# A change to a kernel

A Trainium2 kernel in Tile. Each change is traced through the code before it is run; then its result is given, and at the end why.

## The reference

~~~python
import jax, jax.numpy as jnp
from jax import lax
import numpy as np
D_MODEL = 1024
BATCH = 1
SEQ = 1024
DEPTH = 2
FOX_HEADS = 8
FOX_HEAD_DIM = 64
FOX_WIDTH = FOX_HEADS * FOX_HEAD_DIM
RET_HEADS = 4
RET_HEAD_DIM = 128
RET_WIDTH = RET_HEADS * RET_HEAD_DIM
MIX_WIDTH = FOX_WIDTH + RET_WIDTH
IN_COLS = 3 * FOX_WIDTH + FOX_HEADS + 4 * RET_WIDTH
D_FF = 4 * D_MODEL
Q_BLOCK = 128
RET_CHUNK = 128
ROPE_BASE = 10000.0
LN_EPS = 1e-5
GN_EPS = 1e-5
DEEPNORM_ALPHA = (2 * DEPTH) ** 0.25
DEEPNORM_BETA = (8 * DEPTH) ** -0.25
kernel_name = "fox_retention_hybrid_deepnorm"
SPLITS = [FOX_WIDTH, 2 * FOX_WIDTH, 3 * FOX_WIDTH, 3 * FOX_WIDTH + FOX_HEADS,
          3 * FOX_WIDTH + FOX_HEADS + RET_WIDTH, 3 * FOX_WIDTH + FOX_HEADS + 2 * RET_WIDTH,
          3 * FOX_WIDTH + FOX_HEADS + 3 * RET_WIDTH]
def layernorm(x, g, b):
    xf = x.astype(jnp.float32)
    mu = jnp.mean(xf, axis=-1, keepdims=True)
    var = jnp.mean(jnp.square(xf - mu), axis=-1, keepdims=True)
    y = (xf - mu) * lax.rsqrt(var + LN_EPS)
    return (y * g + b).astype(x.dtype)
def rotary(x):
    s, d = x.shape[1], x.shape[-1]
    half = d // 2
    inv_freq = ROPE_BASE ** (-jnp.arange(half, dtype=jnp.float32) / half)
    ang = jnp.arange(s, dtype=jnp.float32)[:, None] * inv_freq[None, :]
    cos = jnp.cos(ang)[None, :, None, :]
    sin = jnp.sin(ang)[None, :, None, :]
    x1, x2 = x[..., :half].astype(jnp.float32), x[..., half:].astype(jnp.float32)
    return jnp.concatenate([x1 * cos - x2 * sin, x1 * sin + x2 * cos], axis=-1).astype(x.dtype)
def fox_attention(q, k, v, log_f):
    b, s, h, d = q.shape
    n_blocks = s // Q_BLOCK
    scale = d ** -0.5
    c = jnp.cumsum(log_f.astype(jnp.float32), axis=1).transpose(0, 2, 1)
    qb = q.reshape(b, n_blocks, Q_BLOCK, h, d).transpose(1, 0, 2, 3, 4)
    cb = c.reshape(b, h, n_blocks, Q_BLOCK).transpose(2, 0, 1, 3)
    key_pos = jnp.arange(s)
    def block(args):
        i, q_i, c_i = args
        scores = jnp.einsum('bqhd,bkhd->bhqk', q_i, k).astype(jnp.float32) * scale
        bias = c_i[..., :, None] - c[..., None, :]
        q_pos = i * Q_BLOCK + jnp.arange(Q_BLOCK)
        causal = key_pos[None, :] <= q_pos[:, None]
        logits = jnp.where(causal, scores + bias, -jnp.inf)
        p = jax.nn.softmax(logits, axis=-1)
        return jnp.einsum('bhqk,bkhd->bqhd', p.astype(v.dtype), v)
    out = lax.map(block, (jnp.arange(n_blocks), qb, cb))
    return out.transpose(1, 0, 2, 3, 4).reshape(b, s, h * d)
def retention_chunkwise(q, k, v, gamma):
    b, s, h, dk = q.shape
    dv = v.shape[-1]
    n_chunks = s // RET_CHUNK
    log_g = jnp.log(gamma)
    idx = jnp.arange(RET_CHUNK, dtype=jnp.float32)
    diff = idx[:, None] - idx[None, :]
    decay_mask = jnp.where(diff >= 0,
                           jnp.exp(log_g[:, None, None] * jnp.maximum(diff, 0.0)), 0.0)
    xi = jnp.exp(log_g[:, None] * (idx + 1.0))[..., None]
    zeta = jnp.exp(log_g[:, None] * (RET_CHUNK - 1.0 - idx))[..., None]
    chunk_decay = jnp.exp(log_g * RET_CHUNK)[:, None, None]
    def to_chunks(t):
        return t.reshape(b, n_chunks, RET_CHUNK, h, t.shape[-1]).transpose(1, 0, 3, 2, 4)
    def step(state, inp):
        q_i, k_i, v_i = inp
        inner = jnp.einsum('bhqd,bhkd->bhqk', q_i, k_i) * decay_mask
        o = (jnp.einsum('bhqk,bhkv->bhqv', inner, v_i)
             + jnp.einsum('bhqd,bhdv->bhqv', q_i * xi, state))
        state = chunk_decay * state + jnp.einsum('bhkd,bhkv->bhdv', k_i * zeta, v_i)
        return state, o
    state0 = jnp.zeros((b, h, dk, dv), jnp.float32)
    _, out = lax.scan(step, state0, (to_chunks(q), to_chunks(k), to_chunks(v)))
    return out.transpose(1, 0, 3, 2, 4).reshape(b, s, h, dv)
def head_groupnorm(x, g):
    xf = x.astype(jnp.float32)
    mu = jnp.mean(xf, axis=-1, keepdims=True)
    var = jnp.mean(jnp.square(xf - mu), axis=-1, keepdims=True)
    return ((xf - mu) * lax.rsqrt(var + GN_EPS) * g).astype(x.dtype)
def hybrid_layer(x, w_in, w_out, w_ff1, w_ff2, ln1_g, ln1_b, ln2_g, ln2_b, b_forget, ret_gn_g, gamma):
    b, s, _ = x.shape
    proj = jnp.einsum('bsd,dc->bsc', x, w_in)
    fq, fk, fv, f_logit, rq, rk, rv, rg = jnp.split(proj, SPLITS, axis=-1)
    fshape = (b, s, FOX_HEADS, FOX_HEAD_DIM)
    log_f = jax.nn.log_sigmoid((f_logit + b_forget).astype(jnp.float32))
    fox_out = fox_attention(fq.reshape(fshape), fk.reshape(fshape), fv.reshape(fshape), log_f)
    rshape = (b, s, RET_HEADS, RET_HEAD_DIM)
    q_r = rotary(rq.reshape(rshape))
    k_r = rotary(rk.reshape(rshape)) * (RET_HEAD_DIM ** -0.5)
    ret = retention_chunkwise(q_r, k_r, rv.reshape(rshape), gamma)
    ret = head_groupnorm(ret, ret_gn_g).reshape(b, s, RET_WIDTH).astype(x.dtype)
    ret_out = jax.nn.silu(rg) * ret
    mixed = jnp.concatenate([fox_out.astype(x.dtype), ret_out], axis=-1)
    mix = jnp.einsum('bsc,cd->bsd', mixed, w_out)
    x = layernorm(DEEPNORM_ALPHA * x + mix, ln1_g, ln1_b)
    hid = jnp.square(jax.nn.relu(jnp.einsum('bsd,df->bsf', x, w_ff1)))
    ff = jnp.einsum('bsf,fd->bsd', hid, w_ff2)
    return layernorm(DEEPNORM_ALPHA * x + ff, ln2_g, ln2_b)
def setup_inputs(seed: int = 0) -> dict:
    key = jax.random.key(seed)
    ks = jax.random.split(key, 12)
    f32 = jnp.float32
    x = jax.random.normal(ks[0], (BATCH, SEQ, D_MODEL), f32)
    w_in = jax.random.normal(ks[1], (DEPTH, D_MODEL, IN_COLS), f32) * D_MODEL ** -0.5
    col = jnp.arange(IN_COLS)
    is_value = (((col >= SPLITS[1]) & (col < SPLITS[2]))
                | ((col >= SPLITS[5]) & (col < SPLITS[6])))
    w_in = w_in * jnp.where(is_value, DEEPNORM_BETA, 1.0).astype(f32)
    w_out = jax.random.normal(ks[2], (DEPTH, MIX_WIDTH, D_MODEL), f32) * (MIX_WIDTH ** -0.5 * DEEPNORM_BETA)
    w_ff1 = jax.random.normal(ks[3], (DEPTH, D_MODEL, D_FF), f32) * (D_MODEL ** -0.5 * DEEPNORM_BETA)
    w_ff2 = jax.random.normal(ks[4], (DEPTH, D_FF, D_MODEL), f32) * (D_FF ** -0.5 * DEEPNORM_BETA)
    ln1_g = 1.0 + 0.02 * jax.random.normal(ks[5], (DEPTH, D_MODEL), f32)
    ln1_b = 0.02 * jax.random.normal(ks[6], (DEPTH, D_MODEL), f32)
    ln2_g = 1.0 + 0.02 * jax.random.normal(ks[7], (DEPTH, D_MODEL), f32)
    ln2_b = 0.02 * jax.random.normal(ks[8], (DEPTH, D_MODEL), f32)
    b_forget = jax.random.uniform(ks[9], (DEPTH, FOX_HEADS), f32, 1.0, 5.0)
    ret_gn_g = 1.0 + 0.02 * jax.random.normal(ks[10], (DEPTH, RET_HEADS, RET_HEAD_DIM), f32)
    return {"x": x, "w_in": w_in, "w_out": w_out, "w_ff1": w_ff1, "w_ff2": w_ff2,
            "ln1_g": ln1_g, "ln1_b": ln1_b, "ln2_g": ln2_g, "ln2_b": ln2_b,
            "b_forget": b_forget, "ret_gn_g": ret_gn_g}
def reference(x, w_in, w_out, w_ff1, w_ff2, ln1_g, ln1_b, ln2_g, ln2_b, b_forget, ret_gn_g):
    gamma = 1.0 - jnp.exp2(-5.0 - jnp.arange(RET_HEADS, dtype=jnp.float32))
    for layer in range(DEPTH):
        x = hybrid_layer(x, w_in[layer], w_out[layer], w_ff1[layer], w_ff2[layer],
                         ln1_g[layer], ln1_b[layer], ln2_g[layer], ln2_b[layer],
                         b_forget[layer], ret_gn_g[layer], gamma)
    return x
_drawn_inputs = setup_inputs
def setup_inputs(seed=0):
    import zlib
    import numpy as np
    out = dict(_drawn_inputs(seed))
    spreads = {}
    factors = {'ret_gn_g': 8.0}
    for name, (base, spread) in spreads.items():
        noise = np.random.default_rng([zlib.crc32(name.encode()), seed]).standard_normal(out[name].shape)
        drawn = base * np.exp(spread * noise) if base else spread * noise
        out[name] = __import__('jax').numpy.asarray(drawn.astype(out[name].dtype))
    for name, factor in factors.items():
        out[name] = (out[name] * factor).astype(out[name].dtype)
    return out
~~~

## The kernel

This version passes the check below. Parts that the changes do not touch are left out, as marked.

~~~python
from contextlib import ExitStack
import numpy as np
import concourse.bass as bass
import concourse.tile as tile
from concourse import mybir
from concourse._compat import with_exitstack
F32 = mybir.dt.float32
F32R = mybir.dt.float32r
BF16 = mybir.dt.bfloat16
AF = mybir.ActivationFunctionType
ALU = mybir.AluOpType
PSUM = bass.MemoryType.PSUM
DRAM = bass.MemoryType.DRAM
P = 128
S = 1024
D = 1024
L = 2
FH, FD = 8, 64
RH, RD = 4, 128
NT = S // P
C_FQ, C_FK, C_FV = 0, 512, 1024
C_RQ, C_RK, C_RV, C_RG = 1544, 2056, 2568, 3080
ALPHA = (2 * L) ** 0.25
EPS = 1e-5
# ... lines 25 to 34 stand in the diff
    ang = np.arange(S, dtype=np.float32)[:, None] * inv.astype(np.float32)[None, :]
    rope = np.stack([np.cos(ang), np.sin(ang)], axis=1).astype(np.float32)
    eye = np.eye(P, dtype=np.float32)
    j, i = np.meshgrid(np.arange(P), np.arange(P), indexing="ij")
    keep = (j <= i).astype(np.float32)
# ... lines 40 to 49 left out
def hybrid_trunk(ctx: ExitStack, tc, x, w_in, w_out, w_ff1, w_ff2, ln1_g, ln1_b, ln2_g, ln2_b,
                 b_forget, ret_gn_g, cst_d, rope_d, out):
    nc = tc.nc
    A, V, G, PE, SP = nc.scalar, nc.vector, nc.gpsimd, nc.tensor, nc.sync
    cp = ctx.enter_context(tc.tile_pool(name="cp", bufs=1))
    act = ctx.enter_context(tc.tile_pool(name="act", bufs=ACT_SLOTS))
    wp = ctx.enter_context(tc.tile_pool(name="wp", bufs=RING))
    dp = ctx.enter_context(tc.tile_pool(name="dp", bufs=1, space=DRAM))
    ps_mm = ctx.enter_context(tc.tile_pool(name="psmm", bufs=2, space=PSUM))
    ps_qk = ctx.enter_context(tc.tile_pool(name="psqk", bufs=2, space=PSUM))
    ps_tr = ctx.enter_context(tc.tile_pool(name="pstr", bufs=2, space=PSUM))
    ps_pv = ctx.enter_context(tc.tile_pool(name="pspv", bufs=2, space=PSUM))
    cst = cp.tile([P, 576], F32, tag="cst", name="cst")
    SP.dma_start(cst, cst_d)
    ident = cst[:, 0:128]
    keep2 = cst[:, 128:384]
    gq = cst[:, 512:544]
    gk = cst[:, 544:576]
    ibf = cp.tile([P, P], BF16, tag="ibf", name="ibf")
    V.tensor_copy(ibf, ident)
    mbf = cp.tile([P, P], BF16, tag="mbf", name="mbf")
# ... lines 71 to 77 stand in the diff
    v_d = dp.tile([S, FH, 2, FD], F32R, tag="v_d", name="v_d")
    c_d = dp.tile([FH, S], F32, tag="c_d", name="c_d")
    r_d = dp.tile([S, RH * RD], F32, tag="r_d", name="r_d")
    x_d = dp.tile([S, D], F32, tag="x_d", name="x_d")
    uid = [0]
    def nm(s):
        uid[0] += 1
        return f"{s}_{uid[0]}"
    rot = [0]
    def bank():
        rot[0] += 1
# ... lines 89 to 94 stand in the diff
            V.tensor_tensor(lo, src, hi.bitcast(F32), op=ALU.subtract)
        else:
            A.mul(hi, src, scale)
            V.scalar_tensor_tensor(lo, src, scale, hi.bitcast(F32), op0=ALU.mult, op1=ALU.subtract)
    specs, order = {}, []
    def spec(key, ap):
        specs[key] = ap
        order.append(key)
    for l in range(L):
        wi = w_in[l].rearrange("(k p) c -> p k c", p=P)
        wo = w_out[l].rearrange("(k p) c -> p k c", p=P)
        w1 = w_ff1[l].rearrange("(k p) c -> p k c", p=P)
# ... lines 107 to 111 left out
        for r in range(2):
            for name, c0 in (("rq", C_RQ), ("rk", C_RK), ("rg", C_RG), ("rv", C_RV)):
                block((name, r), c0 + 256 * r, 256)
        for p in range(FH // 2):
            for name, c0 in (("fq", C_FQ), ("fk", C_FK)):
                spec((l, name, p), wi[:, :, c0 + 128 * p : c0 + 128 * p + 128])
# ... lines 118 to 130 stand in the diff
        key = order[emitted[0]]
        emitted[0] += 1
        src = specs[key]
        _, kk, cc = src.shape
        st = wp.tile([P, kk, cc], F32, tag="wst", name=nm("wst"), bufs=2)
        SP.dma_start(st, src)
        hi = wp.tile([P, kk, cc], F32R, tag="whi", name=nm("whi"))
        lo = wp.tile([P, kk, cc], F32R, tag="wlo", name=nm("wlo"))
        split(hi, lo, st)
        loaded[key] = (hi, lo)
    def weight(*key):
        while emitted[0] < min(len(order), place[key] + 1 + AHEAD):
            load_next()
        return loaded.pop(key)
    def mm3(ps, lhs, rhs, ks, first=True, last=True):
        n = len(ks)
        for i, k in enumerate(ks):
            for j, (a, b) in enumerate(((1, 0), (0, 1), (0, 0))):
                PE.matmul(ps, lhs(a, k), rhs(b, k), start=first and i == 0 and j == 0,
                          stop=last and i == n - 1 and j == 2)
# ... lines 151 to 154 left out
        def tile(self, part, g, h):
            key = (part, g, h)
            if key not in self.t:
                self.t[key] = self.pool.tile([P, 4, 512], F32R, tag=self.tag, name=nm(self.tag))
            return self.t[key]
        def at(self, part, k, t0, n):
            t = self.t[(part, k // 4, t0 // 512)]
            return t[:, k % 4, t0 % 512 : t0 % 512 + n]
    def transpose_in(dst, src, tt, groups=2):
        for g in range(groups):
            tr = ps_tr.tile([P, 4, P], F32, tag="tr", name=nm("tr"))
            for j in range(4):
                PE.transpose(tr[:, j, :], src[:, (4 * g + j) * P : (4 * g + j + 1) * P], ident)
            o = (tt % 4) * P
            split(dst.tile(0, g, tt // 4)[:, :, o : o + P], dst.tile(1, g, tt // 4)[:, :, o : o + P], tr)
    def rstd_of(pool, mv, n):
        sd = pool.tile([P, n], F32, tag="sd", name=nm("sd"), bufs=2)
        G.tensor_scalar(sd, mv[:, :, 1], EPS, 1.0, op0=ALU.add, op1=ALU.mult)
        rs = pool.tile([P, n], F32, tag="rs", name=nm("rs"), bufs=2)
        G.tensor_tensor(rs, sd, half[:, 0:n], op=ALU.pow)
# ... lines 175 to 205 stand in the diff
        z = pool.tile([P, NT, FH], F32, tag="z", name=nm("z"), bufs=1)
        for tt in range(NT):
            ps = bank()
            mm3(ps[:, 0:264], lambda a, k: xT.at(a, k, tt * P, P), lambda b, k: wv[k // 4][b][:, k % 4, :], range(8))
            store(ps[:, 0:256], tt, 1, 4)
            V.tensor_tensor(z[:, tt, :], ps[:, 256:264], bf, op=ALU.add)
        return z
    def forget_sums(z, pool):
# ... lines 214 to 217 left out
        na, e, u, d, ru, ln, sp = (t(s) for s in ("f_na", "f_e", "f_u", "f_d", "f_ru", "f_ln", "f_sp"))
        V.scalar_tensor_tensor(na, zf, -1.0, zf, op0=ALU.mult, op1=ALU.min)
        A.activation(e, na, AF.Exp)
        V.tensor_scalar(u, e, 1.0, None, op0=ALU.add)
        V.scalar_tensor_tensor(d, u, -1.0, e, op0=ALU.add, op1=ALU.subtract)
        V.reciprocal(ru, u)
        A.activation(ln, u, AF.Ln)
        V.tensor_tensor(d, d, ru, op=ALU.mult)
# ... lines 226 to 239 stand in the diff
            for tp in range(NT // 2):
                ps = bank()
                for j in range(2):
# ... lines 243 to 250 stand in the diff
                rb = pool.tile([P, 2, 2, 2, 64], F32, tag="rb", name=nm("rb"), bufs=2)
                for j in range(2):
                    tt = 2 * tp + j
                    for h in range(2):
                        sc = gt[:, tt * RH + 2 * r + h : tt * RH + 2 * r + h + 1]
                        for o, tab in ((ra, cos), (rb, sin)):
                            V.scalar_tensor_tensor(o[:, j, h], p4[:, j, h], sc,
                                                   tab[:, tt, :].unsqueeze(1).broadcast_to([P, 2, 64]),
                                                   op0=ALU.mult, op1=ALU.mult)
                nat = pool.tile([P, 2, 2, 2, 64], F32, tag="n" + name, name=nm("n" + name), bufs=4 if natural is not None else 2)
                for j in range(2):
                    G.tensor_tensor(nat[:, j, :, 0, :], ra[:, j, :, 0, :], rb[:, j, :, 1, :], op=ALU.subtract)
# ... lines 263 to 275 stand in the diff
        kT = rotate("rk", gk, kn)
        gates = []
        for tp, ps in project("rg"):
            gt = pool.tile([P, 2, 256], F32, tag="gt", name=nm("gt"), bufs=4)
            A.activation(gt.rearrange("p a b -> p (a b)"), ps, AF.Silu)
# ... lines 281 to 327 stand in the diff
                ps = ps_mm.tile([P, 512], F32, tag="mm", name=nm("mm"))
# ... lines 329 to 339 stand in the diff
            t = pool.tile([P, RH * RD], F32, tag="rl", name=nm("rl"), bufs=1)
# ... lines 341 to 350 stand in the diff
            for part in range(2):
                kt = pool.tile([P, S], F32R, tag=f"ks{part}", name=nm("ks"), bufs=2)
# ... lines 353 to 421 stand in the diff
            cos = pool.tile([P, NT, 64], F32, tag="cos", name=nm("cos"))
# ... lines 423 to 467 stand in the diff
            if c < 4:
                return mix[c][:, part, t0 : t0 + n]
            return mr.at(part, c - 4, t0, n)
        with tc.tile_pool(name=f"p3_{l}", bufs=1) as pool:
            acc = []
            for tp in range(NT // 2):
                if tp == 0:
                    a = pool.tile([P, 2, D], F32, tag="acc", name=nm("acc"))
# ... lines 476 to 480 left out
            lg = pool.tile([P, D], F32, tag="lg", name=nm("lg"))
            lb = pool.tile([P, D], F32, tag="lb", name=nm("lb"))
# ... lines 483 to 488 left out
                        x1T.t[(part, g, hf)] = pool.tile([P, 4, 512], F32R, tag="x1T", name=nm("x1T"), bufs=8)
            stats = pool.tile([P, NT, 2, 6], F32, tag="stats", name=nm("stats"))
            for dq in range(4):
                w = {g: weight(l, "wo", dq, g) for g in (1, 0)}
                for tp in range(NT // 2):
# ... lines 494 to 497 left out
                    zz = acc[tp][:, :, 256 * dq : 256 * dq + 256]
                    V.scalar_tensor_tensor(zz, zz, ALPHA, ps.rearrange("p (j n) -> p j n", j=2), op0=ALU.mult, op1=ALU.add)
                    if dq % 2 == 1:
                        for j in range(2):
                            V.bn_stats(stats[:, 2 * tp + j, dq // 2, :], acc[tp][:, j, 512 * (dq // 2) : 512 * (dq // 2) + 512])
# ... lines 503 to 555 stand in the diff
        layer(l, xT, nxt)
        xT = nxt
_INS = ['x', 'w_in', 'w_out', 'w_ff1', 'w_ff2', 'ln1_g', 'ln1_b', 'ln2_g', 'ln2_b', 'b_forget', 'ret_gn_g']
def kernel(**inputs):
# ... lines 560 to 563 left out
    def put(name, a):
        arrays[name] = a
        args.append(nc.dram_tensor(name, a.shape, mybir.dt.from_np(a.dtype), kind="ExternalInput").ap())
# ... lines 567 to 572 left out
    args.append(nc.dram_tensor("out_0_dram", (S, D), F32, kind="ExternalOutput").ap())
# ... lines 574 to 577 left out
~~~

## The check

Each version is built for the chip and then run in the instruction-level simulator with its race detector on. The run must end, and the outputs must be finite and agree with the reference within bounds. A version can fail by a data race, a semaphore race, a deadlock, NaN or inf, wrong values, a read of memory that it has not written, or a refusal by the build. The simulator fills memory that was never written with NaN and refuses most reads of bytes that still belong to an earlier tile. Tile gives a tile its slot at its first write; tiles of one tag take their slots in the order in which the code first writes them, while other ready work may be reordered; a deadlock over slots is found when the kernel is built. The race detector takes semaphore waits and drains, with what follows from them, as order. Queue order serves between TensorE's matmuls and transposes, except in the row-tile case below; on another engine it does not order a compute instruction's write after an earlier compute instruction's read, whatever the distance. It also counts as data races, when nothing orders them, two engines on one PSUM bank and 32-partition quadrant, reads included; two matmuls from different row tiles of one tiling mode into one bank and quadrant; and two Pool instructions in which different Q7 cores both read or both write the same 16 partitions, the cores being counted from each operand's start partition. A wait on an engine's compute instruction covers its earlier compute instructions. Most reads of SBUF or PSUM bytes last written under another tensor's name are refused, padding included.

## Change 1, to the kernel above

~~~diff
--- before.py
+++ after.py
@@ -25,10 +25,20 @@
 NEG = -1.0e30
 BIG = 3.0e38
 NM = 32
-CH = 2
+CHUNKS = [[2 * c, 2 * c + 1] for c in range(14)] + [[28, 29, 30, 31]]
+CUT1 = 0
+CUT2 = 0
+CUT_FROM = 5
+LN_LAG = 1
+TR_LAG = 2
 ACT_SLOTS = 11
 RING = 4
 AHEAD = 2
+SC_BUFS = 4
+PT_BUFS = 3
+DEPTH = 1
+LAG = 2
+FILL = (16, 16, 16, 16, 16, 16, 8, 8)
 def _consts():
     half = RD // 2
     inv = np.float32(10000.0) ** (-np.arange(half, dtype=np.float32) / np.float32(half))
@@ -71,7 +81,7 @@
     V.tensor_copy(mbf, cst[:, 384:512])
     half = cp.tile([P, 2], F32, tag="half", name="half")
     V.memset(half, -0.5)
-    ones = cp.tile([FH, S], F32, tag="ones", name="ones")
+    ones = cp.tile([FH, 512], F32, tag="ones", name="ones")
     V.memset(ones, 1.0)
     q_d = dp.tile([FH, 2, FD, S], F32R, tag="q_d", name="q_d")
     k_d = dp.tile([FH, 2, FD, S], F32R, tag="k_d", name="k_d")
@@ -89,6 +99,22 @@
         if rot[0] % 2:
             return ps_mm.tile([P, 512], F32, tag="mm", name=nm("mm"))
         return ps_qk.tile([P, 512], F32, tag="qk", name=nm("qk"))
+    waiting = []
+    def defer(n, fn):
+        waiting.append([n, fn])
+    def tick():
+        now = []
+        for it in waiting:
+            it[0] -= 1
+            if it[0] <= 0:
+                now.append(it)
+        for it in now:
+            waiting.remove(it)
+        for it in now:
+            it[1]()
+    def settle():
+        while waiting:
+            tick()
     def split(hi, lo, src, scale=1.0):
         if scale == 1.0:
             A.copy(hi, src)
@@ -118,13 +144,12 @@
         for dq in range(4):
             for g in (1, 0):
                 spec((l, "wo", dq, g), wo[:, 4 * g : 4 * g + 4, 256 * dq : 256 * dq + 256])
-        for c in range(NM // CH + 1):
-            if c < NM // CH:
-                for m in range(CH * c, CH * c + CH):
+        for i, c in enumerate(CHUNKS):
+            for cc in CHUNKS[0:2] if i == 0 else CHUNKS[i + 1 : i + 2]:
+                for m in cc:
                     spec((l, "w1", m), w1[:, :, P * m : P * m + P])
-            if c > 0:
-                for m in range(CH * (c - 1), CH * c):
-                    spec((l, "w2", m), w_ff2[l][P * m : P * m + P, :].unsqueeze(1))
+            for m in c:
+                spec((l, "w2", m), w_ff2[l][P * m : P * m + P, :].unsqueeze(1))
     place = {k: n for n, k in enumerate(order)}
     loaded, emitted = {}, [0]
     def load_next():
@@ -175,31 +200,35 @@
         nb = pool.tile([P, n], F32, tag="nb", name=nm("nb"), bufs=2)
         V.scalar_tensor_tensor(nb, mv[:, :, 0], -1.0, rs, op0=ALU.mult, op1=ALU.mult)
         return rs, nb
-    def layernorm(pool, z, st, g, b):
+    def layernorm(pool, z, st, g, b, cut=0):
         mv = pool.tile([P, 1, 2], F32, tag="mv", name=nm("mv"), bufs=2)
         V.bn_aggr(mv[:, 0, :], st)
         rs, nb = rstd_of(pool, mv, 1)
         A.activation(z, z, AF.Identity, bias=nb, scale=rs)
         V.tensor_tensor(z, z, g, op=ALU.mult)
-        V.tensor_tensor(z[:, 0:512], z[:, 0:512], b[:, 0:512], op=ALU.add)
-        G.tensor_tensor(z[:, 512:1024], z[:, 512:1024], b[:, 512:1024], op=ALU.add)
+        if cut:
+            V.tensor_tensor(z[:, 0:cut], z[:, 0:cut], b[:, 0:cut], op=ALU.add)
+        G.tensor_tensor(z[:, cut:D], z[:, cut:D], b[:, cut:D], op=ALU.add)
     def rows(ap, n):
         return ap.partition_broadcast(n)
-    def project_values(l, xT, pool):
+    def project_values(l, xT, pool, prepare):
         wv = [weight(l, "va", g) for g in range(2)]
         def store(ps, t0, nt, h0):
             vt = pool.tile([P, nt, 4, 2, FD], F32R, tag="vt", name=nm("vt"), bufs=2)
-            src = ps.rearrange("p (t h d) -> p t h d", t=nt, h=4)
-            split(vt[:, :, :, 0, :], vt[:, :, :, 1, :], src)
+            src = ps.rearrange("p (a b d) -> p a b d", b=2, d=FD)
+            v4 = vt.rearrange("p t (a b) s d -> p (t a) (b s) d", b=2)
+            split(v4[:, :, 0:4:3, :], v4[:, :, 1:3, :], src)
             dst = v_d[t0 * P : (t0 + nt) * P, h0 : h0 + 4, :, :]
             SP.dma_start(dst.rearrange("(t p) h s d -> p t (h s d)", p=P).bitcast(F32),
                          vt.rearrange("p t h s d -> p t (h s d)").bitcast(F32))
         for tp in range(NT // 2):
+            prepare(tp + 1)
             ps = bank()
             for j in range(2):
                 mm3(ps[:, 256 * j : 256 * j + 256], lambda a, k: xT.at(a, k, (2 * tp + j) * P, P),
                     lambda b, k: wv[k // 4][b][:, k % 4, :], range(8))
             store(ps, 2 * tp, 2, 0)
+            tick()
         wv = [weight(l, "vb", g) for g in range(2)]
         bf = pool.tile([P, FH], F32, tag="bf", name=nm("bf"), bufs=1)
         SP.dma_start(bf, rows(b_forget[l], P))
@@ -226,14 +255,16 @@
         V.tensor_tensor(ln, ln, d, op=ALU.subtract)
         V.scalar_tensor_tensor(sp, zf, 0.0, ln, op0=ALU.min, op1=ALU.subtract)
         sums = pool.tile([FH, S], F32, tag="f_c", name=nm("f_c"), bufs=1)
-        for g in range(2):
-            tr = ps_tr.tile([FH, 512], F32, tag="tr", name=nm("tr"))
-            for j in range(4):
-                tt = 4 * g + j
-                PE.transpose(tr[:, j * P : (j + 1) * P], sp[:, tt * FH : (tt + 1) * FH], ident)
-            V.tensor_tensor_scan(sums[:, 512 * g : 512 * g + 512], ones[:, 0:512], tr,
-                                 0.0 if g == 0 else sums[:, 511:512], op0=ALU.mult, op1=ALU.subtract)
-        SP.dma_start(c_d, sums)
+        def finish():
+            for g in range(2):
+                tr = ps_tr.tile([FH, 512], F32, tag="tr", name=nm("tr"))
+                for j in range(4):
+                    tt = 4 * g + j
+                    PE.transpose(tr[:, j * P : (j + 1) * P], sp[:, tt * FH : (tt + 1) * FH], ident)
+                V.tensor_tensor_scan(sums[:, 512 * g : 512 * g + 512], ones, tr,
+                                     0.0 if g == 0 else sums[:, 511:512], op0=ALU.mult, op1=ALU.subtract)
+            SP.dma_start(c_d, sums)
+        defer(2, finish)
     def retention(l, r, xT, pool, cos, sin, gn):
         def project(name):
             w = [weight(l, (name, r), g) for g in range(2)]
@@ -243,8 +274,17 @@
                     mm3(ps[:, 256 * j : 256 * j + 256], lambda a, k: xT.at(a, k, (2 * tp + j) * P, P),
                         lambda b, k: w[k // 4][b][:, k % 4, :], range(8))
                 yield tp, ps
+                tick()
         def rotate(name, gt, natural):
             trans = []
+            def turn(nat):
+                tr = ps_tr.tile([P, 2, 2, P], F32, tag="tr", name=nm("tr"))
+                for h in range(2):
+                    for j in range(2):
+                        PE.transpose(tr[:, h, j, :], nat[:, j, h].rearrange("p a d -> p (a d)"), ident)
+                tq = pool.tile([P, 2, 2, P], F32, tag="t" + name, name=nm("t" + name), bufs=4)
+                A.copy(tq, tr)
+                trans.append(tq)
             for tp, ps in project(name):
                 p4 = ps.rearrange("p (t h a d) -> p t h a d", t=2, h=2, a=2)
                 ra = pool.tile([P, 2, 2, 2, 64], F32, tag="ra", name=nm("ra"), bufs=2)
@@ -263,13 +303,7 @@
                     G.tensor_tensor(nat[:, j, :, 1, :], ra[:, j, :, 1, :], rb[:, j, :, 0, :], op=ALU.add)
                 if natural is not None:
                     natural.append(nat)
-                tr = ps_tr.tile([P, 2, 2, P], F32, tag="tr", name=nm("tr"))
-                for h in range(2):
-                    for j in range(2):
-                        PE.transpose(tr[:, h, j, :], nat[:, j, h].rearrange("p a d -> p (a d)"), ident)
-                tq = pool.tile([P, 2, 2, P], F32, tag="t" + name, name=nm("t" + name), bufs=4)
-                A.copy(tq, tr)
-                trans.append(tq)
+                defer(2, lambda nat=nat: turn(nat))
             return trans
         qT = rotate("rq", gq, None)
         kn = []
@@ -281,47 +315,53 @@
             for j in range(2):
                 G.tensor_tensor(gt[:, j, :], gt[:, j, :], gn[:, 256 * r : 256 * r + 256], op=ALU.mult)
             gates.append(gt)
-        state = None
+        states = {}
+        def scores(tp, j, vt):
+            tt = 2 * tp + j
+            pa = ps_tr.tile([P, 512], F32, tag="tr", name=nm("tr"))
+            for h in range(2):
+                PE.matmul(pa[:, h * P : h * P + P], kT[tp][:, h, j, :], qT[tp][:, h, j, :], start=True, stop=True)
+            if tt < NT - 1:
+                for h in range(2):
+                    PE.matmul(pa[:, 256 + h * P : 256 + h * P + P], kn[tp][:, j, h].rearrange("p a d -> p (a d)"),
+                              vt[:, j, h, :], start=True, stop=True)
+            inner = pool.tile([P, 256], F32, tag="inner", name=nm("inner"), bufs=2)
+            V.tensor_tensor(inner, pa[:, 0:256], keep2, op=ALU.mult)
+            if tt < NT - 1:
+                states[tt + 1] = pool.tile([P, 256], F32, tag="state", name=nm("state"), bufs=3)
+                if tt == 0:
+                    V.tensor_copy(states[1], pa[:, 256:512])
+                else:
+                    V.tensor_tensor(states[tt + 1], states[tt], pa[:, 256:512], op=ALU.add)
+            return inner
+        def outputs(tp, j, vt, inner):
+            tt = 2 * tp + j
+            po = ps_pv.tile([P, 512], F32, tag="pv", name=nm("pv"))
+            for h in range(2):
+                hs = slice(h * P, h * P + P)
+                PE.matmul(po[:, hs], inner[:, hs], vt[:, j, h, :], start=True, stop=tt == 0)
+                if tt > 0:
+                    PE.matmul(po[:, hs], qT[tp][:, h, j, :], states[tt][:, hs], start=False, stop=True)
+            st = pool.tile([P, 2, 6], F32, tag="rst", name=nm("rst"), bufs=2)
+            mv = pool.tile([P, 2, 2], F32, tag="rmv", name=nm("rmv"), bufs=2)
+            for h in range(2):
+                V.bn_stats(st[:, h, :], po[:, h * P : h * P + P])
+                V.bn_aggr(mv[:, h, :], st[:, h, :])
+            rs, nb = rstd_of(pool, mv, 2)
+            on = pool.tile([P, 256], F32, tag="on", name=nm("on"), bufs=2)
+            for h in range(2):
+                hs = slice(h * P, h * P + P)
+                A.activation(on[:, hs], po[:, hs], AF.Identity, bias=nb[:, h : h + 1], scale=rs[:, h : h + 1])
+            G.tensor_tensor(on, on, gates[tp][:, j, :], op=ALU.mult)
+            SP.dma_start(r_d[tt * P : tt * P + P, 256 * r : 256 * r + 256], on)
+        def core(tp, vt):
+            inner = [scores(tp, j, vt) for j in range(2)]
+            defer(1, lambda: [outputs(tp, j, vt, inner[j]) for j in range(2)])
         for tp, ps in project("rv"):
-            vt = pool.tile([P, 2, 2, P], F32, tag="rvt", name=nm("rvt"), bufs=2)
+            vt = pool.tile([P, 2, 2, P], F32, tag="rvt", name=nm("rvt"), bufs=3)
             A.copy(vt.rearrange("p a b c -> p (a b c)"), ps)
-            for j in range(2):
-                tt = 2 * tp + j
-                pa = ps_tr.tile([P, 512], F32, tag="tr", name=nm("tr"))
-                for h in range(2):
-                    PE.matmul(pa[:, h * P : h * P + P], kT[tp][:, h, j, :], qT[tp][:, h, j, :], start=True, stop=True)
-                if tt < NT - 1:
-                    for h in range(2):
-                        PE.matmul(pa[:, 256 + h * P : 256 + h * P + P], kn[tp][:, j, h].rearrange("p a d -> p (a d)"),
-                                  vt[:, j, h, :], start=True, stop=True)
-                inner = pool.tile([P, 256], F32, tag="inner", name=nm("inner"), bufs=2)
-                V.tensor_tensor(inner, pa[:, 0:256], keep2, op=ALU.mult)
-                old = state
-                if tt < NT - 1:
-                    state = pool.tile([P, 256], F32, tag="state", name=nm("state"), bufs=2)
-                    if old is None:
-                        V.tensor_copy(state, pa[:, 256:512])
-                    else:
-                        V.tensor_tensor(state, old, pa[:, 256:512], op=ALU.add)
-                po = ps_pv.tile([P, 512], F32, tag="pv", name=nm("pv"))
-                for h in range(2):
-                    hs = slice(h * P, h * P + P)
-                    PE.matmul(po[:, hs], inner[:, hs], vt[:, j, h, :], start=True, stop=old is None)
-                    if old is not None:
-                        PE.matmul(po[:, hs], qT[tp][:, h, j, :], old[:, hs], start=False, stop=True)
-                st = pool.tile([P, 2, 6], F32, tag="rst", name=nm("rst"), bufs=2)
-                mv = pool.tile([P, 2, 2], F32, tag="rmv", name=nm("rmv"), bufs=2)
-                for h in range(2):
-                    V.bn_stats(st[:, h, :], po[:, h * P : h * P + P])
-                    V.bn_aggr(mv[:, h, :], st[:, h, :])
-                rs, nb = rstd_of(pool, mv, 2)
-                on = pool.tile([P, 256], F32, tag="on", name=nm("on"), bufs=2)
-                for h in range(2):
-                    hs = slice(h * P, h * P + P)
-                    A.activation(on[:, hs], po[:, hs], AF.Identity, bias=nb[:, h : h + 1], scale=rs[:, h : h + 1])
-                G.tensor_tensor(on, on, gates[tp][:, j, :], op=ALU.mult)
-                SP.dma_start(r_d[tt * P : tt * P + P, 256 * r : 256 * r + 256], on)
-    def project_qk(l, p, xT, pool):
+            defer(2, lambda tp=tp, vt=vt: core(tp, vt))
+    def project_qk(l, p, xT):
         for name, dst, scale in (("fq", q_d, FD**-0.5), ("fk", k_d, 1.0)):
             w = weight(l, name, p)
             for hf in range(2):
@@ -329,11 +369,12 @@
                 for k in range(8):
                     mm3(ps, lambda a, k: w[a][:, k, :], lambda b, k: xT.at(b, k, 512 * hf, 512), [k], k == 0, k == 7)
                     yield
-                ev = pool.tile([P, 2, 512], F32R, tag="ev", name=nm("ev"), bufs=1)
+                ev = wp.tile([P, 2, 512], F32R, tag="ev", name=nm("ev"), bufs=1)
                 split(ev[:, 0, :], ev[:, 1, :], ps, scale)
                 for a in range(2):
                     SP.dma_start(dst[2 * p + a, :, :, 512 * hf : 512 * hf + 512].rearrange("s d n -> d s n").bitcast(F32),
                                  ev[64 * a : 64 * a + 64].bitcast(F32))
+                tick()
                 yield
     def ret_transposes(mr, pool):
         for tt in range(NT):
@@ -341,10 +382,9 @@
             SP.dma_start(t, r_d[tt * P : tt * P + P, :])
             transpose_in(mr, t, tt, groups=1)
             yield
-    def attention(p, pool, vpad, mix, fill):
-        pv = [ps_pv.tile([P, 512], F32, tag="pv", name=nm("pv")) for _ in range(2)]
-        for e in range(2):
-            h = 2 * p + e
+    def attention(pool, mixes, fill):
+        pv, heads, pvq = {}, {}, []
+        def load(h):
             qs = pool.tile([P, S], F32R, tag="qs", name=nm("qs"), bufs=2)
             SP.dma_start(qs.bitcast(F32), q_d[h].rearrange("s d n -> (s d) n").bitcast(F32))
             ks = []
@@ -353,69 +393,104 @@
                 for a in range(2):
                     SP.dma_start(kt[64 * a : 64 * a + 64].bitcast(F32), k_d[h, part].bitcast(F32))
                 ks.append(kt)
-            vp = vpad[e]
-            for a in range(2):
-                SP.dma_start(vp[:, :, a, 64 * e : 64 * e + 64].bitcast(F32),
-                             v_d[:, h, a, :].rearrange("(t p) d -> p t d", p=P).bitcast(F32))
+            vp = pool.tile([P, NT, P], F32R, tag="vp", name=nm("vp"), bufs=2)
+            SP.dma_start(vp.bitcast(F32), v_d[:, h].rearrange("(t p) s d -> p t (s d)", p=P).bitcast(F32))
             ncb = pool.tile([P, S], F32, tag="ncb", name=nm("ncb"), bufs=1)
             SP.dma_start(ncb, rows(c_d[h], P))
             ref = pool.tile([P, 4], F32, tag="ref", name=nm("ref"), bufs=2)
             G.tensor_scalar(ref, ncb.rearrange("p (a b) -> p a b", b=256)[:, :, 0], -1.0, 1.0, op0=ALU.mult, op1=ALU.mult)
-            for qq in range(4):
-                n = 256 * (qq + 1)
-                rel = pool.tile([P, S], F32, tag="rel", name=nm("rel"), bufs=2)
-                G.tensor_scalar(rel[:, 0:n], ncb[:, 0:n], ref[:, qq : qq + 1], 1.0, op0=ALU.add, op1=ALU.mult)
-                probs = []
-                for rb in (2 * qq, 2 * qq + 1):
-                    ne = (rb + 1) * P
-                    sc = pool.tile([P, S], F32, tag="sc", name=nm("sc"), bufs=3)
-                    mx = None
-                    for c0 in range(0, n, 512):
-                        w = min(512, n - c0)
-                        we = min(w, ne - c0)
-                        ps = ps_qk.tile([P, 512], F32, tag="qk", name=nm("qk"))
-                        last = c0 + w == n
-                        for part in range(2):
-                            PE.matmul(ps[:, 0:w], qs[:, rb * P : rb * P + P], ks[part][:, c0 : c0 + w],
-                                      start=part == 0, stop=part == 1 and not last)
-                        if last:
-                            o = rb * P - c0
-                            PE.matmul(ps[:, o : o + P], ibf, mbf, start=False, stop=True)
-                        m2 = pool.tile([P, 1], F32, tag="mx", name=nm("mx"), bufs=6)
-                        V.tensor_tensor_reduce(out=sc[:, c0 : c0 + we], in0=ps[:, 0:we], in1=rel[:, c0 : c0 + we], scale=-1.0,
-                                               scalar=BIG if mx is None else mx, op0=ALU.add, op1=ALU.min, accum_out=m2)
-                        mx = m2
-                    sm = pool.tile([P, 1], F32, tag="sm", name=nm("sm"), bufs=4)
-                    A.activation(sc[:, 0:ne], sc[:, 0:ne], AF.Exp, bias=mx, scale=-1.0, accum_out=sm)
-                    ri = pool.tile([P, 1], F32, tag="ri", name=nm("ri"), bufs=4)
-                    V.reciprocal(ri, sm)
-                    G.tensor_scalar(sc[:, 0:ne], sc[:, 0:ne], ri, 1.0, op0=ALU.mult, op1=ALU.mult)
-                    probs.append(sc)
-                for jp in range(qq + 1):
-                    diag = jp == qq
-                    tr = ps_tr.tile([P, 4, P], F32, tag="tr", name=nm("tr"))
-                    js = (2 * jp + 1, 2 * jp) if diag else (2 * jp, 2 * jp + 1)
-                    for i, j in enumerate(js):
-                        for rb in range(2):
-                            if diag and i == 0 and rb == 0:
-                                continue
-                            PE.transpose(tr[:, 2 * i + rb, :], probs[rb][:, j * P : j * P + P], ident)
-                    pt = [pool.tile([P, 4, P], F32R, tag=f"pt{a}", name=nm("pt"), bufs=3) for a in range(2)]
-                    f = 1 if diag else 0
-                    if diag:
-                        for a in range(2):
-                            G.memset(pt[a][:, 0, :].bitcast(F32), 0.0)
-                    split(pt[0][:, f:4, :], pt[1][:, f:4, :], tr[:, f:4, :])
-                    o = pv[qq // 2][:, (qq % 2) * 256 : (qq % 2) * 256 + 256]
-                    for i, j in enumerate(js):
-                        for s, (a, b) in enumerate(((1, 0), (0, 1), (0, 0))):
-                            PE.matmul(o, vp[:, j, a, :], pt[b][:, 2 * i : 2 * i + 2, :],
-                                      start=e == 0 and qq % 2 == 0 and jp == 0 and i == 0 and s == 0,
-                                      stop=e == 1 and qq % 2 == 1 and diag and i == 1 and s == 2)
-                if e == 1 and qq % 2 == 1:
-                    hs = slice(512 * (qq // 2), 512 * (qq // 2) + 512)
-                    split(mix[:, 0, hs], mix[:, 1, hs], pv[qq // 2])
-                fill(qq + 1)
+            heads[h] = (qs, ks, ncb, ref, vp)
+        def front(h, qq):
+            if h not in heads:
+                load(h)
+            qs, ks, ncb, ref, _ = heads[h]
+            n = 256 * (qq + 1)
+            rel = pool.tile([P, S], F32, tag="rel", name=nm("rel"), bufs=2)
+            G.tensor_scalar(rel[:, 0:n], ncb[:, 0:n], ref[:, qq : qq + 1], 1.0, op0=ALU.add, op1=ALU.mult)
+            probs = []
+            for rb in (2 * qq, 2 * qq + 1):
+                ne = (rb + 1) * P
+                sc = pool.tile([P, S], F32, tag="sc", name=nm("sc"), bufs=SC_BUFS)
+                mx = None
+                for c0 in range(0, n, 512):
+                    w = min(512, n - c0)
+                    we = min(w, ne - c0)
+                    ps = ps_qk.tile([P, 512], F32, tag="qk", name=nm("qk"))
+                    last = c0 + w == n
+                    for part in range(2):
+                        PE.matmul(ps[:, 0:w], qs[:, rb * P : rb * P + P], ks[part][:, c0 : c0 + w],
+                                  start=part == 0, stop=part == 1 and not last)
+                    if last:
+                        o = rb * P - c0
+                        PE.matmul(ps[:, o : o + P], ibf, mbf, start=False, stop=True)
+                    m2 = pool.tile([P, 1], F32, tag="mx", name=nm("mx"), bufs=6)
+                    V.tensor_tensor_reduce(out=sc[:, c0 : c0 + we], in0=ps[:, 0:we], in1=rel[:, c0 : c0 + we], scale=-1.0,
+                                           scalar=BIG if mx is None else mx, op0=ALU.add, op1=ALU.min, accum_out=m2)
+                    mx = m2
+                sm = pool.tile([P, 1], F32, tag="sm", name=nm("sm"), bufs=4)
+                A.activation(sc[:, 0:ne], sc[:, 0:ne], AF.Exp, bias=mx, scale=-1.0, accum_out=sm)
+                ri = pool.tile([P, 1], F32, tag="ri", name=nm("ri"), bufs=4)
+                V.reciprocal(ri, sm)
+                G.tensor_scalar(sc[:, 0:ne], sc[:, 0:ne], ri, 1.0, op0=ALU.mult, op1=ALU.mult)
+                probs.append(sc)
+            return probs
+        def back(h, qq, probs):
+            for jp in range(qq + 1):
+                diag = jp == qq
+                tr = ps_tr.tile([P, 4, P], F32, tag="tr", name=nm("tr"))
+                js = (2 * jp + 1, 2 * jp) if diag else (2 * jp, 2 * jp + 1)
+                for i, j in enumerate(js):
+                    for rb in range(2):
+                        if diag and i == 0 and rb == 0:
+                            continue
+                        PE.transpose(tr[:, 2 * i + rb, :], probs[rb][:, j * P : j * P + P], ident)
+                pt = [pool.tile([P, 4, P], F32R, tag=f"pt{a}", name=nm("pt"), bufs=PT_BUFS) for a in range(2)]
+                f = 1 if diag else 0
+                if diag:
+                    for a in range(2):
+                        G.memset(pt[a][:, 0, :].bitcast(F32), 0.0)
+                split(pt[0][:, f:4, :], pt[1][:, f:4, :], tr[:, f:4, :])
+                pvq.append((h, qq, jp, js, pt))
+                if len(pvq) > LAG:
+                    values(*pvq.pop(0))
+        def values(h, qq, jp, js, pt):
+            p, e = h // 2, h % 2
+            diag = jp == qq
+            hq = qq // 2
+            if (h, hq) not in pv:
+                pv[(h, hq)] = ps_pv.tile([P, 512], F32, tag="pv", name=nm("pv"))
+            ob = pv[(h, hq)]
+            vp = heads[h][4]
+            for i, j in enumerate(js):
+                for b in range(2):
+                    PE.matmul(ob[:, (qq % 2) * 256 : (qq % 2) * 256 + 256], vp[:, j, :], pt[b][:, 2 * i : 2 * i + 2, :],
+                              start=qq % 2 == 0 and jp == 0 and i == 0 and b == 0,
+                              stop=qq % 2 == 1 and diag and i == 1 and b == 1)
+            if qq % 2 == 1 and diag:
+                if p not in mixes:
+                    mixes[p] = act.tile([P, 2, S], F32R, tag="act", name=nm("mix"))
+                m = mixes[p]
+                own = slice(64 * e, 64 * e + 64)
+                oth = slice(64 - 64 * e, 128 - 64 * e)
+                hs = slice(512 * hq, 512 * hq + 512)
+                ot = pool.tile([P, 512], F32, tag="ot", name=nm("ot"), bufs=2)
+                A.copy(ot, ob)
+                ox = pool.tile([P, 512], F32, tag="ox", name=nm("ox"), bufs=2)
+                SP.dma_start(ox[own], ot[oth])
+                V.tensor_tensor(ot[own], ot[own], ox[own], op=ALU.add)
+                split(m[own, 0, hs], m[own, 1, hs], ot[own])
+        steps = [(h, qq) for h in range(FH) for qq in range(4)]
+        pend = []
+        for st in steps:
+            pend.append((st, front(*st)))
+            fill(*st)
+            if len(pend) > DEPTH:
+                (h, qq), probs = pend.pop(0)
+                back(h, qq, probs)
+        for (h, qq), probs in pend:
+            back(h, qq, probs)
+        while pvq:
+            values(*pvq.pop(0))
     def layer(l, xT, nxt):
         src = x if l == 0 else x_d
         with tc.tile_pool(name=f"p1_{l}", bufs=1) as pool:
@@ -423,45 +498,48 @@
             sin = pool.tile([P, NT, 64], F32, tag="sin", name=nm("sin"))
             rp = rope_d.rearrange("(t p) s d -> p t s d", p=P)
             gn = pool.tile([P, RH * RD], F32, tag="gn", name=nm("gn"))
+            staged = {}
+            def fetch(tp):
+                xs = act.tile([P, 2, D], F32, tag="act", name=nm("xs"))
+                for j in range(2):
+                    SP.dma_start(xs[:, j, :], x[(2 * tp + j) * P : (2 * tp + j + 1) * P, :])
+                staged[tp] = xs
+            def prepare(tp):
+                if l == 0 and tp < NT // 2:
+                    for j in range(2):
+                        transpose_in(xT, staged[tp][:, j, :], 2 * tp + j)
             if l == 0:
-                for tp in range(NT // 2):
-                    xs = act.tile([P, 2, D], F32, tag="act", name=nm("xs"))
-                    for j in range(2):
-                        SP.dma_start(xs[:, j, :], x[(2 * tp + j) * P : (2 * tp + j + 1) * P, :])
-                    for j in range(2):
-                        transpose_in(xT, xs[:, j, :], 2 * tp + j)
+                fetch(0)
+                load_next()
+                load_next()
+                for tp in range(1, NT // 2):
+                    fetch(tp)
+                prepare(0)
             SP.dma_start(cos, rp[:, :, 0, :])
             SP.dma_start(sin, rp[:, :, 1, :])
             SP.dma_start(gn, rows(ret_gn_g[l].rearrange("h d -> (h d)"), P))
-            z = project_values(l, xT, pool)
+            z = project_values(l, xT, pool, prepare)
             forget_sums(z, pool)
             for r in range(2):
                 retention(l, r, xT, pool, cos, sin, gn)
-        mix = []
+            for _ in project_qk(l, 0, xT):
+                pass
+            settle()
+        mix = {}
         mr = Tokens(act, "act")
         with tc.tile_pool(name=f"p2_{l}", bufs=1) as pool:
-            vpad = []
-            for e in range(2):
-                vp = pool.tile([P, NT, 2, P], F32R, tag=f"vp{e}", name=nm("vp"))
-                V.memset(vp[:, :, :, 64 * (1 - e) : 64 * (1 - e) + 64].bitcast(F32), 0.0)
-                vpad.append(vp)
-            for _ in project_qk(l, 0, xT, pool):
-                pass
             def rest():
                 for p in range(1, FH // 2):
-                    yield from project_qk(l, p, xT, pool)
+                    yield from project_qk(l, p, xT)
                 yield from ret_transposes(mr, pool)
             work = rest()
-            def fill(n):
-                for _ in range(2 * n):
+            done = [0, 0.0]
+            def fill(h, qq):
+                done[1] += FILL[h] * (qq + 1) / 10
+                while done[0] < done[1]:
+                    done[0] += 1
                     next(work, None)
-            for p in range(FH // 2):
-                m = act.tile([P, 2, S], F32R, tag="act", name=nm("mix"))
-                attention(p, pool, vpad, m, fill)
-                mix.append(m)
-                if p == FH // 2 - 2:
-                    for _ in range(36 * (p + 1)):
-                        pass
+            attention(pool, mix, fill)
             for _ in work:
                 pass
         def mixed(part, c, t0, n):
@@ -503,53 +581,70 @@
                     if dq == 3:
                         for j in range(2):
                             tt = 2 * tp + j
-                            layernorm(pool, acc[tp][:, j, :], stats[:, tt], lg, lb)
-                            transpose_in(x1T, acc[tp][:, j, :], tt)
+                            zt = acc[tp][:, j, :]
+                            defer(LN_LAG, lambda zt=zt, tt=tt: (
+                                layernorm(pool, zt, stats[:, tt], lg, lb, CUT1),
+                                defer(TR_LAG, lambda: transpose_in(x1T, zt, tt))))
+                        tick()
             lg2 = pool.tile([P, D], F32, tag="lg", name=nm("lg"))
             lb2 = pool.tile([P, D], F32, tag="lb", name=nm("lb"))
             SP.dma_start(lg2, rows(ln2_g[l], P))
             SP.dma_start(lb2, rows(ln2_b[l], P))
             stats2 = pool.tile([P, NT, 2, 6], F32, tag="stats2", name=nm("stats2"))
-            def ff1(m):
-                w = weight(l, "w1", m)
-                hid = act.tile([P, 2, S], F32R, tag="act", name=nm("hid"))
-                for hf in range(2):
-                    hs = slice(512 * hf, 512 * hf + 512)
-                    ps = bank()
-                    mm3(ps, lambda a, k: w[a][:, k, :], lambda b, k: x1T.at(b, k, 512 * hf, 512), range(8))
-                    r = pool.tile([P, 512], F32, tag="relu", name=nm("relu"), bufs=1)
-                    A.activation(r, ps, AF.Relu)
-                    A.activation(hid[:, 0, hs], r, AF.Square)
-                    G.tensor_tensor(r, r, r, op=ALU.mult)
-                    V.tensor_tensor(hid[:, 1, hs], r, hid[:, 0, hs].bitcast(F32), op=ALU.subtract)
-                return hid
-            def ff2(c, hids):
-                w = [weight(l, "w2", CH * c + i) for i in range(CH)]
+            ws, hid = {}, {}
+            def ff1(m, hf):
+                if hf == 0:
+                    ws[m] = weight(l, "w1", m)
+                    hid[m] = act.tile([P, 2, S], F32R, tag="act", name=nm("hid"))
+                w = ws[m]
+                hs = slice(512 * hf, 512 * hf + 512)
+                ps = bank()
+                mm3(ps, lambda a, k: w[a][:, k, :], lambda b, k: x1T.at(b, k, 512 * hf, 512), range(8))
+                r = pool.tile([P, 512], F32, tag="relu", name=nm("relu"), bufs=1)
+                A.activation(r, ps, AF.Relu)
+                A.activation(hid[m][:, 0, hs], r, AF.Square)
+                G.tensor_tensor(r, r, r, op=ALU.mult)
+                V.tensor_tensor(hid[m][:, 1, hs], r, hid[m][:, 0, hs].bitcast(F32), op=ALU.subtract)
+                tick()
+            def ff2(ms):
+                w = {m: weight(l, "w2", m) for m in ms}
+                final = ms[-1] == NM - 1
                 for tt in range(NT):
                     z = acc[tt // 2][:, tt % 2, :]
                     for dh in range(2):
                         ds_ = slice(512 * dh, 512 * dh + 512)
                         ps = bank()
-                        mm3(ps, lambda a, f: hids[f][:, a, tt * P : tt * P + P], lambda b, f: w[f][b][:, 0, ds_], range(CH))
-                        if c == 0:
+                        mm3(ps, lambda a, f: hid[f][:, a, tt * P : tt * P + P], lambda b, f: w[f][b][:, 0, ds_], ms)
+                        if ms[0] == 0:
                             V.scalar_tensor_tensor(z[:, ds_], z[:, ds_], ALPHA, ps, op0=ALU.mult, op1=ALU.add)
                         else:
                             V.tensor_tensor(z[:, ds_], z[:, ds_], ps, op=ALU.add)
-                        if c == NM // CH - 1:
+                        if final:
                             V.bn_stats(stats2[:, tt, dh, :], z[:, ds_])
-                    if c == NM // CH - 1:
-                        layernorm(pool, z, stats2[:, tt], lg2, lb2)
-                        if nxt is None:
-                            SP.dma_start(out[tt * P : tt * P + P, :], z)
-                        else:
-                            SP.dma_start(x_d[tt * P : tt * P + P, :], z)
-                            transpose_in(nxt, z, tt)
-            prev = None
-            for c in range(NM // CH + 1):
-                cur = [ff1(m) for m in range(CH * c, CH * c + CH)] if c < NM // CH else None
-                if prev is not None:
-                    ff2(c - 1, prev)
-                prev = cur
+                    if final:
+                        def end(z=z, tt=tt):
+                            layernorm(pool, z, stats2[:, tt], lg2, lb2, CUT2 if tt < CUT_FROM or nxt is not None else 512)
+                            if nxt is None:
+                                SP.dma_start(out[tt * P : tt * P + P, :], z)
+                            else:
+                                SP.dma_start(x_d[tt * P : tt * P + P, :], z)
+                                defer(TR_LAG, lambda: transpose_in(nxt, z, tt))
+                        defer(LN_LAG, end)
+                        tick()
+                if final and nxt is None:
+                    settle()
+            for hf in range(2):
+                for c in CHUNKS[0:2]:
+                    for m in c:
+                        ff1(m, hf)
+                if hf == 0:
+                    settle()
+            for i, c in enumerate(CHUNKS):
+                if i > 0 and i + 1 < len(CHUNKS):
+                    for m in CHUNKS[i + 1]:
+                        for hf in range(2):
+                            ff1(m, hf)
+                ff2(c)
     xT = Tokens(act, "act")
     for l in range(L):
         nxt = Tokens(act, "act") if l + 1 < L else None
~~~

### Trace

1. Hunks in order.
 - Constants: `CHUNKS` is 14 pairs plus `[28, 29, 30, 31]`. `DEPTH`, `LAG`, `FILL`, `SC_BUFS` and the lags are new.
 - `ones` shrinks to `[FH, 512]`.
 - `defer`/`tick`/`settle` form a trace-time queue.
 - The weight order for w1/w2 follows `CHUNKS`.
 - `layernorm` gains `cut`.
 - `project_values` gains `prepare`, and V is stored with hi/lo swapped for odd heads.
 - `forget_sums` defers its transposes, scan and store to `c_d`.
 - Retention is split into `turn`, `scores`, `outputs` and `core`, all deferred. State has 3 slots, rvt has 3.
 - `project_qk` takes `ev` from `wp` and ticks.
 - Attention becomes `load`, `front`, `back` and `values`, with tiles `vp`, `ot`, `ox`. PV adds its two partition halves afterwards.
 - `layer` prefetches x, and `fill` is paced by `FILL`.
 - Phase 3 uses `ff1(m, hf)`, `ff2(ms)` and deferred layernorms.

2. The queue. `defer(1, fn)` followed by `tick()` runs fn in that tick. An item added by a running fn is not in `now`, so it starts counting at the next tick. `settle` empties nested items too. In retention, `defer(2, ...)` in body tp runs at the tick after body tp+1, so two `nrq` tiles are live in 2 slots. The last rk `turn` runs in an rg tick, before any `core` uses `kT`. The default arguments `nat=nat`, `tp=tp`, `vt=vt` fix the loop values. `settle()` stands before the p1 pool closes, so no deferred work outlives its tiles.

3. Does the V layout match the attention sum? In `v4`, index (b s) is 0 = even hi, 1 = even lo, 2 = odd lo, 3 = odd hi. The slice `0:4:3` is {0, 3} for hi and `1:3` is {1, 2} for lo, so each lo is paired with its own head's hi. In `values`, lhsT `vp[:, j, :]` has 128 columns, so one half of `ob` holds hi·p and the other lo·p. `SP.dma_start(ox[own], ot[oth])` moves the other half across, and the add has both SBUF inputs starting at `own`, one quadrant. `ox` is read only on `own`, which the DMA wrote. The arithmetic closes.

4. PSUM flags in `values`. For qq=0 the first matmul has `start`, covering the bank on all four quadrants. For qq=1 the other 256 columns begin without it and find clear bits, so they overwrite, which is the Trainium skill's rule for two groups sharing a bank. The last product of qq=1 carries `stop`. The next half-head uses another `pv` tile. This holds.

5. Slots for x in layer 0: four `xs` plus four xT tiles of half 0 are 8 of 11. `prepare(2)` needs four more, with `xs` 0 and 1 already read, so 10 are live. Weights: `weight(l,"w1",2)` already wants slot 5 of 4 for w2 0, which waits for the reads of w1 0 in the hf=1 pass. Those reads need only `x1T`, `hid` slots and PSUM, none behind w2 0, so other ready work can proceed and no cycle appears. The final `ff2` in layer 0 uses `acc` 1 to 3, 4 hid and 8 nxt tiles, 15 in all, against 11 slots. The tiles past the eleventh wait for the last reads of `acc` 1 and for the tt=7 reads of hid, none of which needs a tile past the eleventh.

6. Are `q_d` and `k_d` written before `load(h)` reads them? Pair 0 is projected completely before phase 2 by `for _ in project_qk(l, 0, xT): pass`. Pairs 1 to 3 come only from `rest()`, advanced by `fill`.

7. Yields of one `project_qk`: 2 names × 2 halves × (8 in the k loop + 1 after the stores) = 36. The removed loop `range(36 * (p + 1))` has the same number. Yields 1–9 are fq half 0, 10–18 fq half 1, 19–27 fk half 0, 28–36 fk half 1. The half's DMA into `dst` is traced only when resuming from its eighth k yield, thus during the 36th `next` for fk half 1.

8. Advance per head: `done[1] += FILL[h] * (qq + 1) / 10` with FILL 16 gives 1.6, 4.8, 9.6, 16. After heads 0 and 1 the target is 32, and even a rounding error upward gives at most 33 calls. The removed `fill(qq + 1)` ran `2 * n`, which is 20 per head and 40 per pair, enough for 36.

9. Step (2, 0) calls `front(2, 0)` before its own `fill`. Head 2 is not in `heads`, so `load(2)` runs. The generator is at yield 32 or 33, inside fk half 1 at k=4 or 5. `q_d[2]` is complete, `k_d[2, :, :, 0:512]` is written, and `k_d[2, :, :, 512:1024]` has no writer traced yet.

10. Does a line still close it? `SP.dma_start(kt[64 * a : 64 * a + 64].bitcast(F32), k_d[h, part].bitcast(F32))` reads all 1024 columns. Dependencies follow trace order, so the later store of fk half 1 becomes a write after this read, not its producer. `DEPTH` and `LAG` delay only `back` and `values`, never `load`. `heads[2]` is stored once and not reloaded. In layer 0 these DRAM bytes have never been written.

11. Consequences. Columns 512 onward of `ks` for head 2 enter the score matmuls at qq=2 (c0=512) and qq=3. If the NaN fill is only copied by the DMA, the scores become NaN there. Head 3 shares the fault only if its load also comes early. It runs after 48 calls, past 36, so it is whole. Head 4 loads after 64 of 72 calls and head 6 after 96 of 108, both short. In layer 1 the same places would hold layer 0's keys, which are finite but wrong.

12. Remaining places. Total fill is 112 of 116, and `for _ in work` drains the rest. mr tiles begin after all projections, when xT is free; 8 xT plus three mix tiles make 11. If mix 3 comes before that, it waits on projections that need no act slot. `ones` is used at 512 wide, its full width. `CUT1 = 0` skips an empty slice, and the add falls to Pool on SBUF only. `ref` and `rel` keep their form.

13. Ranking: the early `load(2)` is fixed in trace order and holds on every schedule. The slot waits of step 5 are only possible trouble. The forecast is a read of DRAM in `k_d` that was never written, showing as NaN if the read itself is let through.

Verdict before the run: it reads memory that it has not written, or goes out of bounds (chance of passing: 4 in 100).

### Result

The version produced NaN or inf.

~~~text
NonfiniteError: k_d_89 has 32768 nan elements, 50%
~~~

## Trying a fix

Steps 8 to 11 found it. `k_d_89` is `k_d`; one `k_d[h, part]` read holds 64 × 1024 = 65536 elements, and its columns 512 to 1023 are the 32768, 50%. `FILL` yields 32 or 33 of 36 calls before `load(2)`. A repair must reach 36, 72 and 108 before heads 2, 4 and 6.

~~~diff
--- before.py
+++ after.py
@@ -39,5 +39,5 @@
 DEPTH = 1
 LAG = 2
-FILL = (16, 16, 16, 16, 16, 16, 8, 8)
+FILL = (18, 18, 18, 18, 18, 18, 4, 4)
 def _consts():
     half = RD // 2
~~~

Six heads at 18 give 36, 72 and 108 calls before the loads of heads 2, 4 and 6. A sum rounded down still reaches the whole number, since `done[0]` counts integers. Heads 6 and 7 add 8 calls for the transposes, 116 in all. No tile grows. `mr` now precedes mix 3, but every projection is traced before it, so `xT` frees eight slots. The remaining risk is a hidden race or wrong value later in the changed phases. Chance of passing: 82 in 100.

The patched version passed the check.

The run confirms that `FILL` at 18 brings the build and both layers through the check; the patched version was not run on a chip. The patch cures the order. It gives up part of the pacing: heads 6 and 7 are set to 8 calls instead of 16. The call counts given before the run are those of exact arithmetic. In double precision `done[1]` comes out just above 36, 72, 108 and 112 after heads 1, 3, 5 and 6, so one more call has been made at each of these points. The loads still follow their stores, and call 113, which first writes the last two `mr` tiles, is traced before mix 3. A count enforced inside `load` would also mend it.

## Why change 1 failed

The deciding rule is Tile's: it orders accesses as traced, so a store traced after a read becomes a write after that read and never its producer.

The earlier kernel was protected by `for _ in range(2 * n)`: 40 calls per pair, before the next pair's load. A chip would be harmed: the keys are not there, and layer 1 would use layer 0's (not run).

The trace in hindsight. The cause was reached; steps 7 to 10 decided it and hold. Step 13 named a read of unwritten `k_d` that may show as NaN, and that is how it was reported.

One remark on step 2's "no deferred work outlives its tiles": the `settle()` it rests on stands before the p1 pool closes only. In layer 0 `if final and nxt is None: settle()` does not run, so `transpose_in(nxt, z, tt)` for tt=6 and tt=7 is traced in layer 1's first two ticks, after the p3 pool has closed; but that `z` is in `acc[3]`, a tile of the `act` pool, which is still open. The patched version keeps those lines and passes, so this is not the fault.

Step 13 left the slot waits of step 5 as only possible trouble. The patched version keeps those lines, so they do not deadlock the build; the failing run also got past building. Step 11's spread into the scores is not shown by a run. No deciding step rested on left-out lines.

To carry over. When a producer is a generator advanced by pacing numbers, count its yields up to the last store and compare with the calls made before the consumer's read is traced, for every head that triggers a load.
